# A change to a kernel

A Trainium2 kernel in Tile. Each change is traced through the code before it is run; then its result is given, and at the end why.

## The inputs

From the reference program:

~~~python
D_MODEL = 1024
BATCH = 1
SEQ = 512
DEPTH = 2
N_EVEN = (DEPTH + 1) // 2
N_ODD = DEPTH // 2
POOL_WINDOWS = (2, 4, 8, 16)
POOL_GROUPS = 4
POOL_WIDTH = D_MODEL // 2
POOL_GDIM = POOL_WIDTH // POOL_GROUPS
SGU_GROUPS = 4
SGU_WIDTH = D_MODEL // 2
SGU_GDIM = SGU_WIDTH // SGU_GROUPS
SGU_CHUNK = 128
EVEN_IN = POOL_WIDTH + 2 * SGU_WIDTH
EVEN_MIX = POOL_WIDTH + SGU_WIDTH
NSA_HEADS = 8
NSA_KV_GROUPS = 2
NSA_HPG = NSA_HEADS // NSA_KV_GROUPS
NSA_HEAD_DIM = 64
NSA_WIDTH = NSA_HEADS * NSA_HEAD_DIM
NSA_KV_WIDTH = NSA_KV_GROUPS * NSA_HEAD_DIM
CMP_BLOCK = 32
CMP_STRIDE = 16
CMP_HIDDEN = 128
SEL_BLOCK = 64
SEL_TOPK = 16
WINDOW = 512
Q_BLOCK = 128
FORCE_SCORE = 1.0e4
ROPE_THETA = 500000.0
ROPE_DIM = NSA_HEAD_DIM // 4
RET_HEADS = 4
RET_HEAD_DIM = 128
RET_WIDTH = RET_HEADS * RET_HEAD_DIM
RET_CHUNK = 128
RET_THETA = 10000.0
ODD_IN = NSA_WIDTH + 6 * NSA_KV_WIDTH + 3 * NSA_HEADS + 4 * RET_WIDTH
ODD_MIX = NSA_WIDTH + RET_WIDTH
NEG_INF = -1.0e30
SEG = 128
def setup_inputs(seed=0):
    out = dict(first_inputs(seed))
    for name, value in second_inputs(seed + 1).items():
        if name != "x":
            out[name + "_2"] = value
    return out
def setup_inputs(seed=0):
    import zlib
    import numpy as np
    out = dict(_drawn_inputs(seed))
    spreads = {}
    factors = {'ev_sgu_ln_b': 4.5,
     'od_cmp_k_pos': 8.0,
     'attn_norm_2': 3.878,
     'out_norm_dil_2': 5.611,
     'out_norm_fox_2': 5.974,
     'ffn_norm_2': 7.216,
     'b_router_group_2': 8.0,
     'b_router_expert_2': 8.0,
     'final_norm_2': 2.728}
    for name, (base, spread) in spreads.items():
        noise = np.random.default_rng([zlib.crc32(name.encode()), seed]).standard_normal(out[name].shape)
        drawn = base * np.exp(spread * noise) if base else spread * noise
        out[name] = __import__('jax').numpy.asarray(drawn.astype(out[name].dtype))
    for name, factor in factors.items():
        out[name] = (out[name] * factor).astype(out[name].dtype)
    return out
~~~

## The kernel

This version passes the check below. Parts that the changes do not touch are left out, as marked.

~~~python
import contextlib
import math
import numpy as np
import concourse.bass as bass
import concourse.tile as tile
from concourse import mybir
from concourse.bass import ds
from concourse.masks import make_identity
F32 = mybir.dt.float32
F32R = mybir.dt.float32r
BF16 = mybir.dt.bfloat16
I32 = mybir.dt.int32
# ... lines 13 to 18 left out
P = 128
T = 512
NT = T // P
D = 1024
KD = D // P
# ... lines 24 to 28 left out
def shape_constants():
# ... lines 30 to 32 left out
    rc = np.zeros((4, 16), f)
    for g, w in enumerate((2, 4, 8, 16)):
        rc[g] = 1.0 / np.minimum(np.arange(16) + 1, w)
    c["c_rc"] = rc
# ... lines 37 to 57 left out
    mult = (dist <= 128).astype(int) + (dist % 4 == 0) + (dist % 16 == 0)
    oh = np.zeros((35, 640), f)
    for j in range(640):
        if dist[j] >= 0 and mult[j] > 0:
            oh[bucket[j], j] = 1.0
            if mult[j] > 1:
                oh[30 + mult[j], j] = 1.0
        else:
            oh[34, j] = 1.0
    c["c_bucket"] = oh
    c["c_mult"] = np.repeat(np.array([[math.log(2.0)], [math.log(3.0)], [NEG]], f), 8, axis=1)
    return c
HOLD_N = 8
FIRST = ("mm",) * 4 + ("px",) * 2
LAG = (0, 1, 2)
QUOTA = (7, 5)
G_CHUNK = [float(np.exp(P * np.log1p(-np.exp2(-5.0 - h)))) for h in range(4)]
def bcast(ap, parts, cols, offset=0):
    return bass.AP(tensor=ap.tensor, offset=ap.offset + offset, ap=[[0, parts], [1, cols]])
class Builder:
    def __init__(self, tc, A, out):
        self.tc, self.nc, self.A, self.out = tc, tc.nc, A, out
        self.n = 0
        self.open = []
    def pool(self, name, bufs=1, side=None, space=None):
        kw = dict(name=name, bufs=bufs, reuse_waits="tile")
        if side:
            kw["side"] = side
        if space is not None:
            kw["space"] = space
            if space == DRAM:
                kw.pop("reuse_waits")
        p = self.tc.alloc_tile_pool(**kw)
        self.open.append(p)
# ... lines 92 to 95 left out
    def close(self):
        for p in reversed(list(self.open)):
            self.done(p)
    def uid(self, s):
        self.n += 1
        return f"{s}_{self.n}"
    def ps(self, tag="mm"):
        return self.psp.tile([P, 512], F32, tag=tag, name=self.uid(tag), bufs=self.psb[tag])
    def psum(self, **bufs):
        if self.psp is not None:
            self.done(self.psp)
        self.psb = bufs
        self.psp = self.pool(self.uid("psum"), space=PSUM)
    def t(self, pool, tag, shape, dt=F32, bufs=None):
        kw = {} if bufs is None else {"bufs": bufs}
        return pool.tile(shape, dt, tag=tag, name=self.uid(tag), **kw)
    def load_unit(self, parts):
        raw = self.t(self.wp, "raw", [P, 2048], F32, bufs=self.RAW)
        for off, a, b, src in parts:
            self.nc.sync.dma_start(raw[:, off:off + a * b].rearrange("p (a b) -> p a b", a=a), src)
        return raw
    def split_w(self, raw, n=2048):
        hi = self.t(self.wp, "whi", [P, 2048], F32R, bufs=self.HL)
        lo = self.t(self.wp, "wlo", [P, 2048], F32R, bufs=self.HL)
        with contextlib.ExitStack() as es:
            for ins in self.hold:
                es.enter_context(self.tc.issue_after(ins.ins))
            self.nc.scalar.activation(hi[:, :n], raw[:, :n], AF.Copy)
            self.nc.vector.tensor_tensor(lo[:, :n], raw[:, :n], hi[:, :n].bitcast(F32), op=ALU.subtract)
        return hi, lo
    def col_unit(self, w, c0, n=256):
        raw = self.load_unit([(0, KD, n, w[:, c0:c0 + n].rearrange("(k p) n -> p k n", p=P))])
        hi, lo = self.split_w(raw, KD * n)
        v = lambda z: z[:, :KD * n].rearrange("p (k n) -> p k n", k=KD)
        return v(hi), v(lo)
    def row_load(self, w, r0, c0=0, n=1024):
        k = 2048 // n
        return self.load_unit([(0, k, n, w[r0:r0 + k * P, c0:c0 + n].rearrange("(k p) n -> p k n", p=P))])
    def row_unit(self, w, r0, c0=0, n=1024, raw=None):
        k = 2048 // n
        hi, lo = self.split_w(self.row_load(w, r0, c0, n)) if raw is None else raw
        v = lambda z: z.rearrange("p (k n) -> p k n", k=k)
        return v(hi), v(lo)
    def mm3(self, out, l, r, first, last):
        mm = self.nc.tensor.matmul
        mm(out, l[0], r[0], start=first, stop=False)
        mm(out, l[0], r[1], start=False, stop=False)
        mm(out, l[1], r[0], start=False, stop=last)
    def rstd(self, ss, n, scale, eps, tag="rs"):
        r = self.t(self.sm, tag, [P, 2], F32, bufs=4)
        self.nc.gpsimd.tensor_scalar(r[:, :n], ss, scale, eps, op0=ALU.mult, op1=ALU.add)
        r2 = self.t(self.sm, tag + "2", [P, 2], F32, bufs=4)
        self.nc.gpsimd.tensor_tensor(r2[:, :n], r[:, :n], self.mhalf[:, :n], op=ALU.pow)
        return r2[:, :n]
# ... lines 150 to 153 left out
    def to_T(self, src, tt, dst, kb0=0, n=None):
        nc = self.nc
        n = n or src.shape[-1] // P
        for j in range(0, n, 4):
            m = min(4, n - j)
            p = self.ps("tp")
            for i in range(m):
                nc.tensor.transpose(p[:, i * P:(i + 1) * P], src[:, (j + i) * P:(j + i + 1) * P], self.ident)
            pv = p[:, :m * P].rearrange("p (k n) -> p k n", k=m)
            h = dst[0][:, kb0 + j:kb0 + j + m, tt * P:(tt + 1) * P]
            l = dst[1][:, kb0 + j:kb0 + j + m, tt * P:(tt + 1) * P]
            a = nc.scalar.activation(h, pv, AF.Copy)
            b = nc.vector.tensor_tensor(l, pv, h.bitcast(F32), op=ALU.subtract)
        return a, b
    def mean_sq(self, ss, j, src, q=None):
        if q is None:
            q = self.t(self.bp, "sq", [P, 512], F32, bufs=2)
        self.nc.scalar.activation(q, src, AF.Square, scale=D ** -0.5, accum_out=ss[:, j:j + 1])
# ... lines 172 to 177 left out
    def pre_norm(self, tt, g, dst):
        nc = self.nc
        ss = self.t(self.sm, "ss", [P, 2], F32, bufs=4)
# ... lines 181 to 198 left out
        for hf in range(2):
# ... lines 200 to 221 left out
    def ffn(self, layer, h, finish):
# ... lines 223 to 228 left out
        def up(c):
# ... lines 230 to 242 left out
            for f in range(2):
                s = self.t(fp, "silu", [P, T], bufs=2)
                nc.scalar.activation(s, pg[f], AF.Silu)
                hf = self.t(fp, "hidf", [P, T], bufs=2)
# ... lines 247 to 250 left out
        def down(items, last):
            un = [self.row_unit(wd, c * 256) for c, _, _ in items]
            n = 2 * len(items)
            for tt in range(NT):
                halves = []
                for hf in range(2):
                    p = self.ps("px")
                    for k in range(n):
                        _, hh, hl = items[k // 2]
# ... lines 260 to 280 left out
    def even(self, h, mix):
        nc, A = self.nc, self.A
# ... lines 283 to 296 left out
        rc = self.t(ep, "rc", [P, 4, 16])
# ... lines 298 to 300 left out
        for kh in range(2):
            hi, lo = self.row_unit(w, kh * 512, 1024, 512, None if kh else self.ahead)
# ... lines 303 to 309 left out
        for tt in range(NT):
# ... lines 311 to 321 left out
        p = self.ps("px")
# ... lines 323 to 337 left out
            py = self.ps("px")
# ... lines 339 to 378 left out
                p = self.ps("tp")
# ... lines 380 to 389 left out
    def angles(self, pool, freq, n, name, half_sin):
# ... lines 391 to 398 left out
        av = ang.rearrange("p a b -> p (a b)")
# ... lines 400 to 420 left out
    def nat_proj(self, w, c0, n, h):
        pv = []
        for kh in range(2):
            raw = self.load_unit([(0, 4, n, w[kh * 512:(kh + 1) * 512, c0:c0 + n].rearrange("(k p) n -> p k n", p=P))])
            hl = [z[:, :4 * n].rearrange("p (k n) -> p k n", k=4) for z in self.split_w(raw, 4 * n)]
            for tt in range(NT):
                if kh == 0:
                    pv.append(self.ps())
                for k in range(4):
                    kb = kh * 4 + k
                    self.mm3(pv[tt][:, :n], [z[:, kb, tt * P:(tt + 1) * P] for z in h], [z[:, k, :] for z in hl],
                             kb == 0, kb == KD - 1)
        return pv
    def odd_tables(self):
        nc, A = self.nc, self.A
        self.tabs = self.pool("tabs", side="right")
        tp = self.pool("angtmp", side="right")
# ... lines 438 to 447 left out
    def odd_ret(self, h, mb):
        nc, A = self.nc, self.A
# ... lines 450 to 489 left out
                tp = self.ps("tp")
# ... lines 491 to 508 left out
                p = self.ps("px")
# ... lines 510 to 520 left out
                po = self.ps("px")
# ... lines 522 to 549 left out
        def rest():
            chain(1, *left)
            self.done(rp)
        return rest
    def nsa(self, np_, cp, h, mixp, mid):
        nc, A = self.nc, self.A
# ... lines 556 to 561 left out
        kh = self.t(np_, "nkh", [P, 4, T], F32R)
        kl = self.t(np_, "nkl", [P, 2, T], F32R)
# ... lines 564 to 580 left out
        for tt in range(NT):
# ... lines 582 to 586 left out
            tp = self.ps("tp")
            nc.tensor.transpose(tp[:, 0:P], n[:, 256:384], self.ident)
            for i in range(2):
                tq = self.ps("tp")
# ... lines 591 to 603 left out
        for tt in range(NT):
# ... lines 605 to 610 left out
            tp = self.ps("tp")
# ... lines 612 to 625 left out
        for i, nm in enumerate(("k", "v")):
# ... lines 627 to 632 left out
            tp = self.ps("tp")
            nc.tensor.transpose(tp[:, 0:16], pos, self.ident[0:16, 0:16])
            nc.vector.tensor_copy(x2[i][:, 2, 0:32:2], tp[:, 0:16])
            ph.append(self.ps("px"))
# ... lines 637 to 643 left out
        for tt in range(NT):
# ... lines 645 to 649 left out
            tp = self.ps("tp")
# ... lines 651 to 655 left out
        for i in range(2):
            w2 = w2s[i]
            bias = self.t(cp, "hb", [P, 1], bufs=2)
# ... lines 659 to 661 left out
            if i == 0:
                pk = self.ps("px")
                nc.tensor.matmul(pk[0:64, 0:62], w2, hid.rearrange("p a b -> p (a b)"), start=True, stop=True)
                src = pk[0:64, 0:62].rearrange("p (a b) -> p a b", a=2)
# ... lines 666 to 674 left out
                    pk = self.ps("px")
# ... lines 676 to 680 left out
        at = self.pool("att")
        o8 = lambda z: z.rearrange("p (a b) -> p a b", a=8)
        S = {}
        def compressed(qt):
            qs = slice(qt * P, (qt + 1) * P)
            st = {}
            def scores():
# ... lines 688 to 693 left out
                nc.vector.tensor_tensor(e, p[:, 0:256].rearrange("p (a b) -> p a b", a=8),
                                        cmask[:, qt:qt + 1, :].to_broadcast([P, 8, 32]), op=ALU.add)
                mx = self.t(at, "cmx", [P, 8], bufs=2)
                nc.vector.tensor_reduce(mx, e, axis=AX.X, op=ALU.max)
                nc.vector.tensor_tensor(e, e, mx.unsqueeze(2).to_broadcast([P, 8, 32]), op=ALU.subtract)
                nc.scalar.activation(e, e, AF.Exp)
                sm = self.t(at, "csm", [P, 8], bufs=2)
                nc.vector.tensor_reduce(sm, e, axis=AX.X, op=ALU.add)
                st["cf"] = cf = self.t(at, "ccf", [P, 8], bufs=2)
                nc.vector.reciprocal(cf, sm)
                nc.vector.scalar_tensor_tensor(cf, cf, tok[:, qt:qt + 1], gate[:, qt, 0:24:3], op0=ALU.mult,
                                               op1=ALU.mult)
            def turn():
                tp = self.ps("tp")
                for g in range(2):
                    nc.tensor.transpose(tp[:, g * P:(g + 1) * P],
                                        st["e"].rearrange("p a b -> p (a b)")[:, g * P:(g + 1) * P], self.ident)
                st["ct"] = ct = self.t(at, "ct", [P, 256])
                nc.scalar.activation(ct, tp[:, 0:256], AF.Copy)
            def values():
                S[qt] = o = self.t(at, "o", [P, 512], bufs=2)
                av = self.ps("px")
                for g in range(2):
                    nc.tensor.matmul(av[:, g * 256:(g + 1) * 256], st["ct"][:, g * P:(g + 1) * P], vbd[:, g, :],
                                     start=True, stop=True)
                nc.vector.tensor_tensor(o8(o), o8(av), st["cf"].unsqueeze(2).to_broadcast([P, 8, 64]), op=ALU.mult)
            return scores, turn, values
        def selected(qt, br, b):
            qs = slice(qt * P, (qt + 1) * P)
            nk = (qt + 1) * P
            key = (qt, br)
            st = {}
            def scores():
                if b == 0:
                    S[key] = [self.t(at, "sums", [P, 4, 2], bufs=2)]
                ps = [self.ps() for _ in range(2)]
                for g in range(2):
                    nc.tensor.matmul(ps[g][:, :nk], q[:, 4 * g + b, qs], kh[:, 2 * br + g, 0:nk], start=True,
                                     stop=False)
                for g in range(2):
                    r = slice(64 * g, 64 * g + 64)
                    nc.tensor.matmul(ps[g][:, :nk], q[r, 4 * g + b, qs], kl[r, br, 0:nk], start=False, stop=False)
                for g in range(2):
                    nc.tensor.matmul(ps[g][:, nk - P:nk], self.identb, self.cmask, start=False, stop=True)
                st["e"] = [self.soft(at, ps[g], None, nk, S[key][0][:, b, g:g + 1]) for g in range(2)]
            def turn():
                st["et"] = [self.keys_first(at, st["e"][g], nk, g) for g in range(2)]
            def values():
                if b == 0:
                    S[key].append(self.ps("px"))
                sums, av = S[key]
                self.pair_av(av[:, b * P:(b + 1) * P], st["et"], qt,
# ... lines 746 to 748 left out
                o = S[qt]
                cf = self.t(at, "scf", [P, 4, 2], bufs=2)
                nc.vector.reciprocal(cf, sums)
                nc.vector.tensor_tensor(cf, cf, gate[:, qt, 1 + br:24:3].rearrange("p (g b) -> p b g", g=2), op=ALU.mult)
                po = self.back(aq, av, ("nat", 1))
                t = self.t(at, "ot", [P, 512])
                nc.vector.tensor_tensor(t.rearrange("p (g b n) -> p b g n", g=2, b=4),
                                        po.rearrange("p (b g n) -> p b g n", g=2, b=4),
                                        cf.unsqueeze(3).to_broadcast([P, 4, 2, 64]), op=ALU.mult)
                nc.gpsimd.tensor_tensor(o, o, t, op=ALU.add)
                if br == 1:
                    self.to_T(o, qt, ma)
            return scores, turn, values
        items = []
        for qt in range(NT):
            items.append(compressed(qt))
            items += [selected(qt, br, b) for br in range(2) for b in range(4)]
        self.staged(items)
        self.done(at)
        self.done(aq)
# ... lines 769 to 788 stand in the diff
        for c in range(0, nk, P):
            nc.tensor.transpose(tp[:, c:c + P], e[:, c:c + P], self.ident)
        et = self.t(pool, "pt", [P, T], bufs=self.PT)
        if odd:
            nc.vector.tensor_copy(et[:, :nk], tp[:, :nk])
        else:
            nc.scalar.activation(et[:, :nk], tp[:, :nk], AF.Copy)
        return et
    def staged(self, items, lag=LAG):
        items = list(items)
        for n in range(len(items) + lag[-1]):
            for k, d in enumerate(lag):
                if 0 <= n - d < len(items):
                    items[n - d][k]()
    def pair_av(self, av, et, qt, v):
        for kb in range(qt + 1):
            for i in range(2):
                self.nc.tensor.matmul(av[64 * i:64 * i + 64], v(i, kb), et[i][:, kb * P:(kb + 1) * P], start=kb == 0,
                                      stop=kb == qt)
    def back(self, pool, av, tag):
        a = self.t(pool, tag[0], [P, 512], bufs=tag[1])
        self.nc.scalar.activation(a, av, AF.Copy)
        po = self.ps("px")
        for b in range(4):
            self.nc.tensor.transpose(po[:, b * P:(b + 1) * P], a[:, b * P:(b + 1) * P], self.ident)
        return po
    def bias_rows(self):
        nc, A = self.nc, self.A
        bp = self.pool("bias", side="right")
# ... lines 818 to 827 left out
        nc.vector.tensor_tensor(ll, rb, lh.bitcast(F32), op=ALU.subtract)
        row = self.t(bp, "row", [8, 640])
        for a, b in ((0, 512), (512, 640)):
            p = self.ps("tp")
# ... lines 832 to 837 left out
        nc.scalar.dma_start(self.gd.rearrange("p a b -> p (a b)"), bcast(gs, P, 8 * 640))
        self.done(bp)
    def stack(self, dst_h, dst_l, src, r, scale=1.0, both=False):
        nc = self.nc
        o = slice(64, 128) if r.start == 0 else slice(0, 64)
        nc.scalar.activation(dst_h[r], src, AF.Copy, scale=scale)
        hv = dst_h[r].bitcast(F32)
        if both:
            nc.scalar.activation(dst_h[o], src, AF.Copy, scale=scale)
            nc.vector.tensor_tensor(dst_l[r], src, hv, op=ALU.subtract)
        elif scale == 1.0:
# ... lines 849 to 865 stand in the diff
                    self.mm3(p, [z[:, which, k, :] for z in u], [z[:, k, :] for z in h], k == 0, k == KD - 1)
                    if k < KD - 1:
                        yield
                for i in range(2):
                    r = slice(64 * i, 64 * i + 64)
                    if which == 0:
                        self.stack(q[:, i, :], None, p[r], r, 0.125)
                    else:
# ... lines 874 to 884 stand in the diff
                for kb in range(KD):
                    self.mm3(p, [z[:, kb, tt * P:(tt + 1) * P] for z in h], [z[:, kb % 4, :] for z in u[kb // 4]], kb == 0,
                             kb == KD - 1)
                    if kb < KD - 1:
                        yield
# ... lines 890 to 938 stand in the diff
                        if k < 3:
                            yield
# ... lines 941 to 954 stand in the diff
        qs = slice(qt * P, nk)
# ... lines 956 to 963 stand in the diff
                nc.tensor.matmul(ps[i][:, :nk], q[:, i, qs], kh[:, i, 0:nk], start=True, stop=False)
            if mask:
                for i in range(2):
                    nc.tensor.matmul(ps[i][:, nk - P:nk], self.identb, self.cmask, start=False, stop=False)
# ... lines 968 to 1008 stand in the diff
        def decay(hd):
# ... lines 1010 to 1023 stand in the diff
            g = self.t(qp, "ng", [P, T])
            nc.scalar.dma_start(g, bcast(A[name], P, 512))
            return g
# ... lines 1027 to 1096 stand in the diff
    def iota(self, pool, tag, n):
        i = self.t(pool, tag + "i", [P, n], I32)
        self.nc.gpsimd.iota(i, pattern=[[1, n]], base=0, channel_multiplier=0)
        f = self.t(pool, tag, [P, n])
        self.nc.vector.tensor_copy(f, i)
        return f
    def logits(self, h, rt, wr):
        nc = self.nc
        hT = self.t(rt, "hT", [P, KD, P])
        for j in range(2):
            p = self.ps("tp")
            for i in range(4):
                nc.tensor.transpose(p[:, i * P:(i + 1) * P], h[:, (4 * j + i) * P:(4 * j + i + 1) * P], self.ident)
            pv = p.rearrange("p (a b) -> p a b", a=4)
            if j:
                nc.scalar.activation(hT[:, 4:8, :], pv, AF.Copy)
# ... lines 1113 to 1115 left out
        for k in range(KD):
            nc.tensor.matmul(p[:, 0:36], hT[:, k, :], wr[:, k, :], start=k == 0, stop=k == KD - 1)
        return p
    def route(self, tt, p, rt, br, st):
# ... lines 1120 to 1123 left out
        nm, pg, s = t("rnm", 1), t("rpg", 8), t("rs", 1)
        nc.vector.tensor_reduce(nm, L[:, 0:4], axis=AX.X, op=ALU.max, negate=True)
        nc.vector.memset(pg, -1.0)
        self.last_act = nc.scalar.activation(pg[:, 0:4], L[:, 0:4], AF.Exp, bias=nm, accum_out=s)
        nc.vector.reciprocal(s, s)
# ... lines 1129 to 1136 left out
        nc.vector.tensor_tensor(tmp, L[:, 4:36].rearrange("p (a b) -> p a b", a=4),
                                og.unsqueeze(2).to_broadcast([P, 4, 8]), op=ALU.mult)
        sel, j8 = t("sel", 8), t("j8", 8, U32)
        v8 = self.t(rt, "v8", [P, 8], bufs=4)
        ex = self.t(rt, "ex", [P, 2], bufs=4)
        nc.vector.tensor_reduce(sel, tmp.rearrange("p a b -> p b a"), axis=AX.X, op=ALU.add)
        nc.vector.max(v8, sel)
        nc.vector.max_index(j8, v8, sel)
        nc.vector.tensor_copy(ex, j8[:, 0:2])
        nc.vector.scalar_tensor_tensor(ex, gi.to_broadcast([P, 2]), 8.0, ex, op0=ALU.mult, op1=ALU.add)
        E = st["E"][:, tt]
        nc.vector.tensor_tensor(E, st["iota"].unsqueeze(1).to_broadcast([P, 2, NE]),
                                ex.unsqueeze(2).to_broadcast([P, 2, NE]), op=ALU.is_equal)
        nc.vector.tensor_tensor(st["Eb"][:, tt, :], E[:, 0, :], E[:, 1, :], op=ALU.add)
        return m8, v8, ex
    def gates(self, tt, rt, got, st):
# ... lines 1153 to 1155 left out
        m8, v8, _ = got
        e1, s2, cw = t("e1", 2), t("rs2", 1), t("cw", NE)
        nc.gpsimd.tensor_scalar(e1, v8[:, 0:2], v8[:, 0:1], None, op0=ALU.subtract)
        self.last_act = nc.scalar.activation(e1, e1, AF.Exp, accum_out=s2)
        nc.vector.reciprocal(s2, s2)
# ... lines 1161 to 1166 left out
        nc.gpsimd.tensor_tensor(st["cw"][:, tt, :, 2:4], cv, st["cw"][:, tt, :, 0:2].bitcast(F32), op=ALU.subtract)
        nc.gpsimd.tensor_tensor(st["wo"][:, tt, :], st["wt"][:, tt, :], st["ov"][:, tt, :], op=ALU.mult)
    def place(self, tt, rt, got, st):
        nc = self.nc
        ex = got[2]
        E = st["E"]
        t = lambda tag, n, dt=F32: self.t(rt, tag, [P, n], dt, bufs=2)
        q = self.ps("tp")
# ... lines 1175 to 1183 left out
        self.last_dve = nc.vector.scalar_tensor_tensor(st["slot"][:, tt, :], ex, float(CAP), rk, op0=ALU.mult, op1=ALU.add)
# ... lines 1185 to 1188 left out
        nc.vector.tensor_scalar(sl, st["slot"][:, tt, :], float(-256 * g), None, op0=ALU.add)
# ... lines 1190 to 1200 left out
        for tt in range(NT):
# ... lines 1202 to 1210 left out
    def tail(self, mix):
        nc, A = self.nc, self.A
        hp = self.hp = self.pool("h2", side="right")
        h2 = [self.t(hp, f"h2{i}", [P, NT, D], F32R) for i in range(2)]
        st = {"wt": self.t(hp, "wt", [P, NT, 2]), "wo": self.t(hp, "wo", [P, NT, 2]),
              "ov": self.t(hp, "ov", [P, NT, 2]),
              "slot": self.t(hp, "slot", [P, NT, 2]), "E": self.t(hp, "E", [P, NT, 2, NE]),
              "Eb": self.t(hp, "Eb", [P, NT, NE], BF16), "ones": self.t(hp, "ones", [P, P], BF16),
              "tri": self.t(hp, "tri", [P, P], BF16)}
# ... lines 1220 to 1225 left out
        self.psum(mm=4, tp=2, px=2)
# ... lines 1227 to 1230 left out
        for n, c0, c1 in (("group", 0, 4), ("expert", 4, 36)):
# ... lines 1232 to 1234 left out
        left, got = [], []
# ... lines 1236 to 1258 left out
        for tt in range(NT - 1):
# ... lines 1260 to 1266 left out
        p = self.ps("tp")
        for tt in range(NT):
# ... lines 1269 to 1294 left out
    def moe(self, h2, st, s1, first):
        nc, A = self.nc, self.A
# ... lines 1297 to 1310 left out
                    p = self.ps("px")
# ... lines 1312 to 1318 left out
                p = self.ps("tp")
# ... lines 1320 to 1324 left out
                pw = self.ps("tp")
# ... lines 1326 to 1337 left out
        def gate_up(p):
# ... lines 1339 to 1341 left out
            for e in range(2):
# ... lines 1343 to 1345 left out
                for half in range(2):
                    r = slice(half * 512, half * 512 + 512)
                    raw = self.t(self.wp, "raw", [P, 2048], F32, bufs=self.RAW)
# ... lines 1349 to 1366 left out
            tp = self.ps("tp")
# ... lines 1368 to 1388 left out
                    p = self.ps("px")
# ... lines 1390 to 1405 left out
        for p in range(NPAIR):
            nxt = None
            if p + 1 < NPAIR:
                if (p + 1) % 2 == 0:
                    dispatch((p + 1) // 2)
                nxt = gate_up(p + 1)
# ... lines 1412 to 1420 left out
    def final(self):
# ... lines 1422 to 1424 left out
        room = []
        def tile_out(tt):
# ... lines 1427 to 1429 left out
            ss = self.t(self.sm, "ss", [P, 2], F32, bufs=4)
# ... lines 1431 to 1438 left out
        nc, tc, A = self.nc, self.tc, self.A
# ... lines 1440 to 1443 left out
        for tt in range(NT):
# ... lines 1445 to 1447 left out
                p = self.ps("tp")
# ... lines 1449 to 1492 left out
        nc, A = self.nc, self.A
        self.RAW, self.HL, self.PE, self.PT = 3, 3, 4, 4
# ... lines 1495 to 1498 left out
        self.wp = self.pool("wp")
        self.ap_ = self.pool("act")
        self.psp = None
        self.psum(mm=4, tp=2, px=2)
        self.dr = self.pool("dram", space=DRAM)
        self.ident = self.t(self.base, "ident", [P, P])
# ... lines 1505 to 1513 left out
    def build(self):
        nc, A = self.nc, self.A
# ... lines 1516 to 1518 left out
        after = [self.spread]
        for tt in range(NT):
# ... lines 1521 to 1533 left out
        mix = self.new_act(mixp, "mix")
# ... lines 1535 to 1540 left out
    def odd(self, h, src=None):
# ... lines 1542 to 1553 left out
    def open_x(self, src, side=None, first=None, w=None):
# ... lines 1555 to 1558 left out
        for tt in range(NT):
# ... lines 1560 to 1567 left out
                    p = self.ps("px")
# ... lines 1569 to 1576 left out
    def boundary(self, wname, mix, post, post_off, pre, pre_off, src, order=(0, 1)):
        A = self.A
# ... lines 1579 to 1584 left out
        ss = [self.t(mp, f"ss{tt}", [P, 2]) for tt in range(NT)]
# ... lines 1586 to 1595 left out
    def ffn_block(self, layer, h, pre, pre_off):
        A = self.A
# ... lines 1598 to 1601 left out
        box = []
        def fin(tt, halves):
# ... lines 1604 to 1606 left out
            ss = self.t(self.sm, "sp", [P, 2], F32, bufs=4)
# ... lines 1608 to 1627 left out
    arrays, A = {}, {}
# ... lines 1629 to 1632 left out
        A[name] = nc.dram_tensor(key, a.shape, mybir.dt.from_np(a.dtype), kind="ExternalInput").ap()
# ... lines 1634 to 1640 left out
~~~

## The check

Each version is built for the chip and then run in the instruction-level simulator with its race detector on. The run must end, and the outputs must be finite and agree with the reference within bounds. A version can fail by a data race, a semaphore race, a deadlock, NaN or inf, wrong values, a read of memory that it has not written, or a refusal by the build. The simulator fills memory that was never written with NaN and refuses most reads of bytes that still belong to an earlier tile. Tile gives a tile its slot at its first write; tiles of one tag take their slots in the order in which the code first writes them, while other ready work may be reordered; a deadlock over slots is found when the kernel is built.

## Change 1, to the kernel above

~~~diff
--- before.py
+++ after.py
@@ -769,20 +769,24 @@
         self.done(np_)
         self.hold = self.marks[-HOLD_N]
         return ma
-    def soft(self, pool, s, bias, nk, acc):
+    def peak(self, pool, s, bias, nk):
         nc = self.nc
         nm = self.t(pool, "nm", [P, 1], bufs=4)
         e = self.t(pool, "pe", [P, T], bufs=self.PE)
         if bias is None:
             red = nc.vector.tensor_reduce(nm, s[:, :nk], axis=AX.X, op=ALU.max, negate=True)
-            ex = nc.scalar.activation(e[:, :nk], s[:, :nk], AF.Exp, bias=nm, accum_out=acc)
-        else:
-            mx = self.t(pool, "mx", [P, 1], bufs=4)
-            red = nc.vector.tensor_tensor_reduce(e[:, :nk], s[:, :nk], bias, 1.0, -3.0e38, ALU.add, ALU.max, mx)
-            nc.gpsimd.tensor_scalar(nm, mx, -1.0, None, op0=ALU.mult)
-            ex = nc.scalar.activation(e[:, :nk], e[:, :nk], AF.Exp, bias=nm, accum_out=acc)
+            return e, s, nm, red
+        mx = self.t(pool, "mx", [P, 1], bufs=4)
+        red = nc.vector.tensor_tensor_reduce(e[:, :nk], s[:, :nk], bias, 1.0, -3.0e38, ALU.add, ALU.max, mx)
+        nc.gpsimd.tensor_scalar(nm, mx, -1.0, None, op0=ALU.mult)
+        return e, e, nm, red
+    def expo(self, got, nk, acc):
+        e, src, nm, red = got
+        ex = self.nc.scalar.activation(e[:, :nk], src[:, :nk], AF.Exp, bias=nm, accum_out=acc)
         self.marks.append((ex, red))
         return e
+    def soft(self, pool, s, bias, nk, acc):
+        return self.expo(self.peak(pool, s, bias, nk), nk, acc)
     def keys_first(self, pool, e, nk, odd):
         nc = self.nc
         tp = self.ps("tp")
@@ -849,17 +853,23 @@
             nc.vector.tensor_tensor(dst_h[o], src, hv, op=ALU.subtract)
         else:
             nc.vector.scalar_tensor_tensor(dst_h[o], src, scale, hv, op0=ALU.mult, op1=ALU.subtract)
-    def pair_unit(self, w, c0):
-        raw = self.load_unit([(j * 1024, KD, P, w[:, c0 + 512 * j:c0 + 512 * j + P].rearrange("(k p) n -> p k n", p=P))
-                              for j in range(2)])
-        return [z.rearrange("p (w k n) -> p w k n", w=2, k=KD) for z in self.split_w(raw)]
+    def halves(self, raw, n=2048, step=1024):
+        hi = self.t(self.wp, "whi", [P, 2048], F32R, bufs=self.HL)
+        lo = self.t(self.wp, "wlo", [P, 2048], F32R, bufs=self.HL)
+        def make(a, b):
+            self.nc.scalar.activation(hi[:, a:b], raw[:, a:b], AF.Copy)
+            self.nc.vector.tensor_tensor(lo[:, a:b], raw[:, a:b], hi[:, a:b].bitcast(F32), op=ALU.subtract)
+        return (hi, lo), [lambda a=a: make(a, min(a + step, n)) for a in range(0, n, step)]
     def pair_piece(self, pool, w, c0, b, h, sets):
-        def prep():
-            return self.pair_unit(w, c0 + b * P)
+        c = c0 + b * P
+        def load():
+            return [self.load_unit([(j * 1024, KD, P, w[:, c + 512 * j:c + 512 * j + P].rearrange("(k p) n -> p k n", p=P))
+                                    for j in range(2)])]
         def run(u):
-            q = self.t(pool, "sq", [P, 2, T], F32R, bufs=3)
-            kh = self.t(pool, "skh", [P, 2, T], F32R, bufs=3)
-            kl = self.t(pool, "skl", [P, T], F32R, bufs=3)
+            u = [z.rearrange("p (w k n) -> p w k n", w=2, k=KD) for z in u[0]]
+            q = self.t(pool, "sq", [P, 2, T], F32R, bufs=2)
+            kh = self.t(pool, "skh", [P, 2, T], F32R, bufs=2)
+            kl = self.t(pool, "skl", [P, T], F32R, bufs=2)
             for which in range(2):
                 p = self.ps()
                 for k in range(KD):
@@ -874,11 +884,12 @@
                         self.stack(kh[:, i, :], kl, p[r], r, both=True)
                 yield
             sets.append((q, kh, kl))
-        return prep, run
+        return load, 2048, run
     def value_piece(self, pool, w, c0, h, box):
-        def prep():
-            return [self.row_unit(w, kh * 512, c0, 512) for kh in range(2)]
+        def load():
+            return [self.row_load(w, kh * 512, c0, 512) for kh in range(2)]
         def run(u):
+            u = [[z.rearrange("p (k n) -> p k n", k=4) for z in y] for y in u]
             v = self.t(pool, "sv", [P, NT, 512], bufs=2)
             for tt in range(NT):
                 p = self.ps()
@@ -890,49 +901,54 @@
                 self.nc.scalar.activation(v[:, tt, :], p, AF.Copy)
                 yield
             box.append(v)
-        return prep, run
+        return load, 2048, run
     def forget_piece(self, pool, w, h, box):
         nc, A = self.nc, self.A
-        def prep():
-            return self.col_unit(w, 3072, 8)
+        def load():
+            return [self.load_unit([(0, KD, 8, w[:, 3072:3080].rearrange("(k p) n -> p k n", p=P))])]
         def run(u):
+            u = [z[:, :KD * 8].rearrange("p (k n) -> p k n", k=KD) for z in u[0]]
+            bf = self.t(pool, "bf", [8, 1])
+            nc.scalar.dma_start(bf, A["b_forget_2"][0].rearrange("(a b) -> a b", b=1))
             p = self.ps()
             for k in range(KD):
                 self.mm3(p[0:8, :], [z[:, k, :] for z in u], [z[:, k, :] for z in h], k == 0, k == KD - 1)
                 if k < KD - 1:
                     yield
-            bf = self.t(pool, "bf", [8, 1])
-            nc.scalar.dma_start(bf, A["b_forget_2"][0].rearrange("(a b) -> a b", b=1))
             room = self.t(self.wp, "raw", [P, 2048], F32, bufs=self.RAW)
             x, a, e, d = (room[0:8, i * T:(i + 1) * T] for i in range(4))
-            nc.vector.tensor_scalar(x, p[0:8, :], bf, None, op0=ALU.add)
-            nc.vector.scalar_tensor_tensor(a, x, -1.0, x, op0=ALU.mult, op1=ALU.max)
-            nc.scalar.activation(e, a, AF.Exp, scale=-1.0)
-            nc.vector.tensor_scalar(a, e, 1.0, None, op0=ALU.add)
-            nc.vector.scalar_tensor_tensor(d, a, -1.0, e, op0=ALU.add, op1=ALU.subtract)
-            nc.scalar.activation(e, a, AF.Ln)
-            nc.vector.reciprocal(a, a)
-            nc.vector.tensor_tensor(d, d, a, op=ALU.mult)
-            nc.vector.tensor_tensor(e, e, d, op=ALU.subtract)
-            nc.vector.scalar_tensor_tensor(x, x, 0.0, e, op0=ALU.min, op1=ALU.subtract)
-            nc.vector.memset(a, 1.0)
-            nc.vector.tensor_tensor_scan(d, a, x, 0.0, ALU.mult, ALU.add)
             c = self.t(pool, "fc", [40, T], F32R)
-            nc.vector.tensor_copy(c, self.ident[0:40, 64:65].to_broadcast([40, T]))
-            nc.vector.tensor_copy(c[0:8], d)
-            nc.vector.tensor_tensor(c[32:40], d, c[0:8].bitcast(F32), op=ALU.subtract)
             sel = self.t(pool, "sel", [40, 8], F32R)
-            nc.vector.tensor_scalar(sel, self.ident[0:40, 0:8], -1.0, None, op0=ALU.mult)
-            nc.vector.tensor_scalar(sel[32:40], self.ident[0:8, 0:8], -1.0, None, op0=ALU.mult)
+            V, S = nc.vector, nc.scalar
+            V.tensor_scalar(x, p[0:8, :], bf, None, op0=ALU.add)
+            self.chores += [
+                lambda: V.scalar_tensor_tensor(a, x, -1.0, x, op0=ALU.mult, op1=ALU.max),
+                lambda: S.activation(e, a, AF.Exp, scale=-1.0),
+                lambda: V.tensor_scalar(a, e, 1.0, None, op0=ALU.add),
+                lambda: (V.scalar_tensor_tensor(d, a, -1.0, e, op0=ALU.add, op1=ALU.subtract),
+                         S.activation(e, a, AF.Ln)),
+                lambda: V.reciprocal(a, a),
+                lambda: V.tensor_tensor(d, d, a, op=ALU.mult),
+                lambda: V.tensor_tensor(e, e, d, op=ALU.subtract),
+                lambda: V.scalar_tensor_tensor(x, x, 0.0, e, op0=ALU.min, op1=ALU.subtract),
+                lambda: V.memset(a, 1.0),
+                lambda: V.tensor_tensor_scan(d, a, x, 0.0, ALU.mult, ALU.add),
+                lambda: V.tensor_copy(c, self.ident[0:40, 64:65].to_broadcast([40, T])),
+                lambda: V.tensor_copy(c[0:8], d),
+                lambda: V.tensor_tensor(c[32:40], d, c[0:8].bitcast(F32), op=ALU.subtract),
+                lambda: (V.tensor_scalar(sel, self.ident[0:40, 0:8], -1.0, None, op0=ALU.mult),
+                         V.tensor_scalar(sel[32:40], self.ident[0:8, 0:8], -1.0, None, op0=ALU.mult)),
+            ]
             box.append((c, sel))
             yield
-        return prep, run
+        return load, KD * 8, run
     def half_out_piece(self, w, act):
-        def prep():
-            return [self.row_unit(w, 0, 512 * hf, 512) for hf in range(2)]
+        def load():
+            return [self.row_load(w, 0, 512 * hf, 512) for hf in range(2)]
         def run(u):
-            for tt in range(NT):
-                for hf in range(2):
+            u = [[z.rearrange("p (k n) -> p k n", k=4) for z in y] for y in u]
+            for hf in range(2):
+                for tt in range(NT):
                     p = self.ps()
                     for k in range(4):
                         self.mm3(p, [a[:, k, tt * P:(tt + 1) * P] for a in act], [z[:, k, :] for z in u[hf]], k == 0, k == 3)
@@ -941,14 +957,28 @@
                     xs = self.x[:, tt, HALF[hf]]
                     self.nc.vector.tensor_tensor(xs, p, xs, op=ALU.add)
                     yield
-        return prep, run
-    @staticmethod
-    def stream(pieces):
-        ready = pieces[0][0]()
-        for n, (_, run) in enumerate(pieces):
-            now = ready
-            ready = pieces[n + 1][0]() if n + 1 < len(pieces) else None
-            yield from run(now)
+        return load, 2048, run
+    def stream(self, pieces):
+        def split(n):
+            got = [self.halves(raw, pieces[n][1]) for raw in raws.pop(n)]
+            return [z for z, _ in got], [f for _, fs in got for f in fs]
+        raws = {n: pieces[n][0]() for n in range(min(2, len(pieces)))}
+        u, steps = split(0)
+        for f in steps:
+            f()
+        for n, (_, _, run) in enumerate(pieces):
+            if n + 2 < len(pieces):
+                raws[n + 2] = pieces[n + 2][0]()
+            nxt, steps = split(n + 1) if n + 1 < len(pieces) else (None, [])
+            for i, _ in enumerate(run(u)):
+                if steps and i % 2:
+                    steps.pop(0)()
+                elif self.chores:
+                    self.chores.pop(0)()
+                yield
+            for f in steps:
+                f()
+            u = nxt
     def item(self, pool, b, qt, sets, v, bias, mask, o, S):
         nc = self.nc
         nk = (qt + 1) * P
@@ -956,8 +986,8 @@
         st = {}
         def scores():
             if qt == 0:
-                S[b] = [bias(2 * b + i) for i in range(2)], self.t(pool, "sums", [P, NT, 2], bufs=3)
-            bt, sums = S[b][:2]
+                S[b] = [self.t(pool, "sums", [P, NT, 2], bufs=3)]
+            bt = bias[b]
             q, kh, kl = sets[b]
             ps = [self.ps("sc") for _ in range(2)]
             for i in range(2):
@@ -968,41 +998,48 @@
             for i in range(2):
                 r = slice(64 * i, 64 * i + 64)
                 nc.tensor.matmul(ps[i][:, :nk], q[r, i, qs], kl[r, 0:nk], start=False, stop=True)
-            st["e"] = [self.soft(pool, ps[i], bt[i](nk), nk, sums[:, qt, i:i + 1]) for i in range(2)]
+            st["p"] = [self.peak(pool, ps[i], bt[i](nk), nk) for i in range(2)]
+        def exps():
+            st["e"] = [self.expo(st["p"][i], nk, S[b][0][:, qt, i:i + 1]) for i in range(2)]
         def turn():
             st["et"] = [self.keys_first(pool, st["e"][i], nk, i) for i in range(2)]
         def values():
             if qt == 0:
                 S[b] += (self.ps("px"),)
-            av = S[b][2]
+            av = S[b][1]
             self.pair_av(av[:, qs], st["et"], qt, lambda i, kb: v[0][:, kb, (2 * b + i) * 64:(2 * b + i + 1) * 64])
             if qt == NT - 1:
-                rc = self.t(pool, "rc", [P, NT, 2], bufs=2)
-                nc.vector.reciprocal(rc, S[b][1])
                 a = self.t(pool, "nat", [P, 512], bufs=1)
                 nc.scalar.activation(a, av, AF.Copy)
-                S[b] += (a, rc)
+                S[b] += (a,)
         def back():
-            _, _, _, a, rc = S[b]
+            _, _, a = S[b]
+            rc = self.t(pool, "rc", [P, NT, 2], bufs=2)
+            nc.vector.reciprocal(rc, S[b][0])
             po = self.ps("tp")
             for c in range(NT):
                 nc.tensor.transpose(po[:, c * P:(c + 1) * P], a[:, c * P:(c + 1) * P], self.ident)
             nc.vector.tensor_tensor(o[:, :, b * P:(b + 1) * P].rearrange("p a (i n) -> p a i n", i=2),
                                     po.rearrange("p (a i n) -> p a i n", a=NT, i=2),
                                     rc.unsqueeze(3).to_broadcast([P, NT, 2, 64]), op=ALU.mult)
-        return scores, turn, values, back if qt == NT - 1 else None
+        return scores, turn, exps, values, back if qt == NT - 1 else None
     def second(self, h, src):
         nc, A = self.nc, self.A
         w = A["w_in_2"][0]
-        self.psum(mm=3, sc=2, tp=2, px=1)
         self.mixd = self.pool("mixd")
         mix = [[self.t(self.mixd, f"mixd{i}", [P, 4, T], F32R) for i in range(2)]]
         qp = self.pool("qkv")
         at = self.pool("att2")
         self.PE, self.PT = 6, 3
         sets, vals, fg, o = ([], []), ([], []), [], []
+        self.chores = []
+        v = self.t(qp, "sv", [P, NT, 512], bufs=2)
+        for tt, p in enumerate(self.nat_proj(w, 1024, 512, h)):
+            nc.scalar.activation(v[:, tt, :], p, AF.Copy)
+        vals[0].append(v)
+        self.psum(mm=3, sc=2, tp=2, px=1)
         def toep(hd):
-            g = self.t(at, "g", [P, T], bufs=3)
+            g = self.t(at, "g", [P, T], bufs=4)
             a = self.gd[0, hd, :]
             nc.sync.dma_start(g, bass.AP(tensor=a.tensor, offset=a.offset + 127, ap=[[8 * 640 - 1, P], [1, T]]))
             return lambda nk: g[:, T - nk:T]
@@ -1010,14 +1047,16 @@
             c, sel = fg[0]
             p = self.ps()
             nc.tensor.matmul(p, sel[:, hd:hd + 1].to_broadcast([40, P]), c, start=True, stop=True)
-            g = self.t(at, "g", [P, T], bufs=3)
+            g = self.t(at, "g", [P, T], bufs=4)
             nc.scalar.activation(g, p, AF.Copy)
             return lambda nk: g[:, 0:nk]
-        def out_norm(tt, o, g):
+        def out_stat(tt, o):
             n = self.t(at, "pe", [P, T], bufs=self.PE)
             ss = self.t(self.sm, "so", [P, 1], bufs=4)
             nc.scalar.activation(n, o[:, tt, :], AF.Square, accum_out=ss)
-            r = self.rstd(ss, 1, 1.0 / 512, 1e-6, "ro")
+            return n, self.rstd(ss, 1, 1.0 / 512, 1e-6, "ro")
+        def out_norm(tt, o, g, got):
+            n, r = got
             nc.vector.scalar_tensor_tensor(n, o[:, tt, :], r, g, op0=ALU.mult, op1=ALU.mult)
             return n
         def norm_gain(name):
@@ -1027,70 +1066,80 @@
         def room():
             self.x = self.t(self.ap_, "actl", [P, NT, D])
             for tt in range(NT):
-                (nc.sync, nc.scalar)[tt % 2].dma_start(self.x[:, tt, :], src[tt * P:(tt + 1) * P, :])
+                nc.sync.dma_start(self.x[:, tt, :], src[tt * P:(tt + 1) * P, :])
             return
             yield
         pair = lambda a, b: self.pair_piece(qp, w, 1536 * a, b, h, sets[a])
-        dense = self.stream([self.value_piece(qp, w, 1024, h, vals[0])] + [pair(0, b) for b in range(4)]
-                            + [self.value_piece(qp, w, 2560, h, vals[1]), pair(1, 0), self.forget_piece(qp, w, h, fg)]
+        dense = self.stream([pair(0, 0), self.forget_piece(qp, w, h, fg), pair(0, 1), pair(0, 2),
+                             self.value_piece(qp, w, 2560, h, vals[1]), pair(0, 3), pair(1, 0)]
                             + [pair(1, b) for b in range(1, 4)]
-                            + [(lambda: None, lambda _: room()), self.half_out_piece(A["w_out_2"][0], mix[0])])
+                            + [(lambda: [], 0, lambda _: room()), self.half_out_piece(A["w_out_2"][0], mix[0])])
         def pull(n):
             for _ in range(n):
                 next(dense, None)
         def until(done):
             while not done():
                 next(dense)
-        until(lambda: vals[0] and sets[0])
         items = []
         for a in range(2):
-            o.append(None)
-            S = {}
+            S, B = {}, {}
             for b in range(4):
                 for qt in range(NT):
-                    items.append((a, b, qt, S))
+                    items.append((a, b, qt, S, B))
         built = {}
         late = {}
         def at_slot(n, f):
             late.setdefault(n, []).append(f)
-        with self.tc.manual_schedule(engines={mybir.EngineType.PE}):
+        def biases(a, b):
+            return [(toep, decay)[a](2 * b + i) for i in range(2)]
+        with self.tc.manual_schedule(engines={mybir.EngineType.PE, mybir.EngineType.DVE, mybir.EngineType.Activation}):
+            until(lambda: sets[0])
+            items[0][4][0] = biases(0, 0)
+            until(lambda: fg)
             for n in range(len(items) + 2):
                 if n < len(items):
-                    a, b, qt, S = items[n]
+                    a, b, qt, S, B = items[n]
                     if b == 0 and qt == 0:
-                        o[a] = self.t(qp, "o", [P, NT, 512])
-                    until(lambda: len(sets[a]) > b and (a == 0 or fg))
-                    built[n] = self.item(at, b, qt, sets[a], vals[a], (toep, decay)[a], a == 1, o[a], S)
+                        o.append(self.t(qp, "o", [P, NT, 512], bufs=2))
+                    until(lambda: len(sets[a]) > b)
+                    built[n] = self.item(at, b, qt, sets[a], vals[a], B, a == 1, o[a], S)
                     built[n][0]()
                 if n >= 2:
-                    a, b, qt, _ = items[n - 2]
+                    a, b, qt, _, _ = items[n - 2]
                     until(lambda: vals[a])
-                    built[n - 2][2]()
-                    if built[n - 2][3]:
-                        at_slot(n + 1, built[n - 2][3])
+                    built[n - 2][3]()
+                    if built[n - 2][4]:
+                        at_slot(n + 1, built[n - 2][4])
                     if (a, b, qt) == (0, 3, 3):
                         g = norm_gain("out_norm_dil_2")
                         for tt in range(NT):
                             box = []
-                            at_slot(n + 2 + tt, lambda tt=tt, box=box: box.append(out_norm(tt, o[0], g)))
-                            at_slot(n + 3 + tt, lambda tt=tt, box=box: self.to_T(box[0], tt, mix[0]))
+                            at_slot(n + 2 + tt, lambda tt=tt, box=box: box.append(out_stat(tt, o[0])))
+                            at_slot(n + 3 + tt, lambda tt=tt, box=box: box.append(out_norm(tt, o[0], g, box.pop())))
+                            at_slot(n + 4 + tt, lambda tt=tt, box=box: self.to_T(box[0], tt, mix[0]))
                 if 1 <= n <= len(items):
                     built[n - 1][1]()
-                for f in late.pop(n, []):
+                if n < len(items):
+                    built[n][2]()
+                for f in reversed(late.pop(n, [])):
                     f()
+                if n + 1 < len(items) and items[n + 1][2] == 0:
+                    a, b, _, _, B = items[n + 1]
+                    B[b] = biases(a, b)
                 pull(QUOTA[n >= 16])
+            g = norm_gain("out_norm_fox_2")
+            act = self.t(self.ap_, "acth", [P, KD, T], F32R)
+            mix.append([act[:, 4 * i:4 * i + 4, :] for i in range(2)])
             for n in sorted(late):
                 for f in late.pop(n):
                     f()
+            got = [out_stat(tt, o[1]) for tt in range(NT)]
             for _ in dense:
                 pass
-        act = self.t(self.ap_, "acth", [P, KD, T], F32R)
-        mix.append([act[:, 4 * i:4 * i + 4, :] for i in range(2)])
+            for tt in range(NT):
+                self.to_T(out_norm(tt, o[1], g, got[tt]), tt, mix[1])
         self.yroom = [[act[:, 4 * i + k, :] for k in range(4)] for i in range(2)]
         self.droom = [self.t(self.mixd, f"mixd{e}", [P, 2, D]) for e in range(2)]
-        g = norm_gain("out_norm_fox_2")
-        for tt in range(NT):
-            self.to_T(out_norm(tt, o[1], g), tt, mix[1])
         self.done(at)
         self.done(qp)
         return mix[1]
~~~

### Trace

1. The diff, in order.
 - `soft` becomes `peak` (tags `nm`, `pe`, `mx`) plus `expo`.
 - `pair_unit` becomes `halves`, with tags `whi`/`wlo` written in 1024-column steps.
 - `pair_piece`: `sq`, `skh`, `skl` go from `bufs=3` to `bufs=2`, and loading is split from splitting.
 - `value_piece`, `forget_piece` and `half_out_piece` return `load, n, run`. The forget arithmetic moves into `self.chores`, on a `raw` tile.
 - `stream` loads two pieces ahead and splits one ahead.
 - `item`: `exps` is separated from `scores`, and biases come from a dict.
 - `second`: the first value projection runs through `nat_proj` before `self.psum(mm=3, sc=2, tp=2, px=1)`, `g` gets 4 slots, the pieces are reordered, and `out_norm` is split.
 - `manual_schedule` now covers PE, DVE and Activation; it covered PE alone.

2. `peak`/`expo`. With a bias, `tensor_tensor_reduce` on DVE reads one PSUM tile and writes `e`; `expo` then reads `e`. The `sc` slot is therefore freed by the DVE reduce and not by the exponential. Without a bias `src` is `s`, as `soft` had it. Bytes and names match.

3. `halves` and `raw`. The pieces are P0 pair00, P1 forget, P2 pair01, P3 pair02, P4 value, P5 pair03, P6 pair10, P7 to P9 pair11 to pair13, room, then half_out. `HL` is 3. While P3 runs, its own `whi` and the two of P4 make three; while P4 runs, its two and P5's one make three. For `raw` with 3 slots, the second value load of P4 waits for pair02's raw (split during P2) or for `room` (chores during P2 and P3). Both readers come after loads already issued, so this closes.

4. Chores. Are `c` and `sel` written before `decay` reads them? There are 15 entries. Each 16-yield pair piece has two steps, taken at odd `i`, which leaves 14 yields that each pop a chore; P2 and P3 finish the list. The first `decay` is at n=15, far later. In the fourth entry `d` reads `e` before `Ln` overwrites it, and code order holds that. This closes.

5. Yield counts, needed for slot order. A pair piece yields 7+1 per `which`, so 16. Forget gives 7+1 = 8. Value gives 4 x 8 = 32. Cumulative ends: P0 16, P1 24, P2 40, P3 56, P4 88, P5 104, P6 120, P7 136, P8 152, P9 168. The first write of a piece's `sq` is `self.stack(q[:, i, :], None, p[r], r, 0.125)`, run just before the piece's eighth yield: pair01 at pull 32, pair02 at 48, pair03 at 96, pair10 at 112, pair11 at 128, pair12 at 144, pair13 at 160.

6. Pulls made. `until(lambda: sets[0])` ends on pull 17 and `until(lambda: fg)` on pull 24, because `box.append((c, sel))` precedes P1's last yield. Each trip then ends with `pull(QUOTA[n >= 16])`: 24+7(n+1) up to n=15, so n=3 ends at 52, n=10 at 101, n=12 at 115, n=13 at 122, n=14 at 129 and n=15 at 136. After that n=16 ends at 141, n=17 at 146, n=18 at 151. No `until` inside the loop pulls more: at n=4 pair01 was appended at pull 41, at n=8 pair02 at 57, at n=12 pair03 at 105, at n=16 pair10 at 121.

7. Two slots of `sq`: does each third tile come after the readers of the first? Pair k is last read by `scores` of item 4k+3.
 - pair02 (pull 48, n=3) comes after scores(3): fine.
 - pair03 (pull 96, n=10) comes after scores(7): fine.
 - pair10 (pull 112, n=12) comes after scores(11): fine.
 - pair11 (pull 128, n=14) needs pair03's slot, whose last reader scores(15) is later in code.

8. Does pair11 hang? ACT stops at the `sq` write, and DVE stops at `scalar_tensor_tensor(dst_h[o], src, scale, hv, ...)`, which reads ACT's half. PE goes on with the matmuls of pull 129, whose `mm` slot is free (three slots; only pair11's first result is held). Then come the scores(15) matmuls. They need both `sc` slots, freed by `peak` of item 14, which precedes the stack on DVE. So PE finishes scores(15), pair03's `sq` is released, and ACT resumes. This one closes.

9. pair12 at pull 144 falls in n=17 (pulls 142 to 146). The two `sq` slots hold pair10 (items 16 to 19) and pair11 (items 20 to 23). Pair12 must take pair10's, which is released only after scores(19). In code order, scores(18) and scores(19) both come later. Following it:
 - ACT stops at pair12's first stack activation.
 - DVE stops at the stack's `scalar_tensor_tensor`, which reads `hv`.
 - PE runs pulls 145 and 146, then scores(18), whose `sc` slots were freed by `peak` of item 17, ahead of the stack on DVE.
 - scores(19) needs `sc` again: `ps = [self.ps("sc") for _ in range(2)]` takes both of the two slots, and item 18 holds them until `peak` of item 18.
 - `peak` of item 18 is a DVE `tensor_tensor_reduce` of trip n=18, behind the blocked stack.

 The cycle is: stack on ACT waits for scores(19) on PE, which waits for peak(18) on DVE, which stands behind the stack's DVE half, which waits for ACT.

10. Can anything reorder to break it? `manual_schedule(engines={PE, DVE, Activation})` now names the two blocked engines, and its apparent purpose is to keep code order on those it names. Its body is not printed. The Trainium skill's ScalarE/VectorE queue rule is strict FIFO, so once emitted in that order the queues cannot pass the stack either. With three slots, pair12 would have taken pair03's slot, free since n=15; the new `bufs=2` removes that. PE may stop even earlier, at turn(17) or values, since their copies also sit on ACT and DVE.

11. The same shape recurs at pair13: pull 160 falls in n=20 (157 to 161), while pair11's last reader is scores(23). So step 9 is no single miscount of one; the quota runs ahead of a two-deep ring by several trips.

12. Remaining places. `pe` with 6 slots: at n=22, items 21 and 22 hold four and two norm tiles remain, six in all, so it fits. `reversed(late...)` gives stat, norm, then to_T of distinct `tt`; `box.pop()` takes the previous slot's pair. `g` with 4 slots: two biases live and two ahead. In the tail, `act` and `mix[1]` are allocated before `to_T` writes them, and `droom` follows. The `nat_proj` values are copied out before the PSUM pool is replaced. All close.

13. Ranking. The `sq` slot cycle of step 9 is fixed by code order and does not depend on timing; nothing earlier fails. The forecast is a deadlock over slots, found when the kernel is built. The one reservation is that the builder's handling of `manual_schedule` is unseen.

Verdict before the run: it deadlocks (chance of passing: 10 in 100).

### Result

The version deadlocked.

~~~text
DeadlockException: Deadlock detected!
Tile actl_2173_11607 (needed by I-11608, InstDMACopy from kernel.py::1069) is waiting for a slot of tag 'actl' of pool 'act' (bufs=1); all of that tag's slots are held by actl_1673_9580.
Tile sq_2053_11179 (needed by I-11251, InstActivation from kernel.py::847) is waiting for a slot of tag 'sq' of pool 'qkv' (bufs=2); all of that tag's slots are held by sq_1967_10840, sq_2001_10987.
Tile raw_2365_12266 (needed by I-12267, InstDMACopy from kernel.py::115) is waiting for a slot of tag 'raw' of pool 'wp' (bufs=3); all of that tag's slots are held by raw_2107_11378, raw_2108_11380, raw_2362_12260.
Tile tp_2086_11297 (needed by I-11298, InstMatmult from kernel.py::1021) is waiting for a slot of tag 'tp' of pool 'psum_1747' (bufs=2); all of that tag's slots are held by tp_2081_11283, tp_2083_11288.
If the tiles on a line above must be live at the same time, raise bufs= for their tag or give some of them another tag.
  line 1684, in kernel: with tile.TileContext(nc) as tc:
~~~

## Trying a fix

Step 9 found it. By count of names, sq_2053 is pair12's tile; sq_1967 and sq_2001 are pair10's and pair11's. PE stops in trip 18, at `back`, with tp_2081 and tp_2083 held by `turn(17)`. `pull` must wait for the scores that free the slot.

~~~diff
--- before.py
+++ after.py
@@ -1077,4 +1077,7 @@
         def pull(n):
             for _ in range(n):
+                k = len(sets[1])
+                if 0 < k < 4 and len(built) < 12 + 4 * k:
+                    return
                 next(dense, None)
         def until(done):
~~~

Pair11, pair12 and pair13 now make their first `sq` write only after scores(15), scores(19) and scores(23), in trips 15, 20 and 24. By count, `until` forces no pull past the gate, and no slot count changes. One `mm` slot stays open during the pauses, leaving two for `decay`. The later output piece still follows its `mix[0]` writes. A fault in the tail or in the reordered ACT and DVE work could still appear. Chance of passing: 76 in 100.

The patched version passed the check.

The run confirms that the order now closes at build; the patched version was not run on a chip. The patch cures the fault with more order than needed. The gate for pair11 was not required: in the failing run `sq_2001` already had its slot. Each gate also closes seven pulls before the `sq` write. It moves filler matmuls out of trips 13, 14, 17, 18 and 22 into later ones. `until` still calls `next(dense)` past the gate. No run tested one gate alone.

## Why change 1 failed

The rule, from the code and the message: under `manual_schedule`, which now names PE, DVE and Activation, a slot's last reader must not wait, even through another engine, for work that stands behind the slot's next writer. Before the change `sq` had three slots and only PE was named.

On a chip. The build stops while the instructions are being ordered, so no program exists and nothing reaches a chip.

The trace in hindsight. Steps 5, 6 and 9 decided it, by the pull, the trip and the slot's last reader.

Step 9 closes the cycle at the wrong place: "scores(19) needs `sc` again". PE stops earlier, in trip 18, at `back` of item 15 for a `tp` slot.

Step 4 counts 15 chores, but the list has 14 entries. It says "P2 and P3 finish the list": one chore is popped at P1's last yield and the other 13 in P2, so P3 pops none. Nor has each pair piece two steps: the steps are those of the next piece, so P0 has one (forget) and P3 has four (the two value tiles). Step 3's "chores during P2 and P3" falls with it.

Step 10 rested on the unprinted `manual_schedule`; the result bears its reading out. Its guess that PE may stop "at turn(17) or values" misses: what both need stands ahead of the stack, and PE passes them in trip 18. Step 8's finding that pair11 gets its slot is borne out by the message. Step 11's second collision, pair13 in n=20, is absent from the patched version: pull 160 falls in n=24, after scores(23).

To carry over. When a change cuts the slots of a tag or fixes the order of more engines, count the trip of each tile's first write against the trip of the last read of the tile whose slot it takes. Include the extra pulls that `until` makes. A write that stands before that read in code order is not yet a fault: pair11's does, and it gets its slot. It is a deadlock when the read, directly or through other engines, waits for work that stands behind the write, as it does for pair12.
